# A change to a kernel

A Trainium2 kernel in raw Bass. Each change is traced through the code before it is run; then its result is given, and at the end why.

## The inputs

From the reference program:

~~~python
D_MODEL = 1024
BATCH = 1
SEQ = 256
DEPTH = 2
DEC_BATCH = 8
DEC_SEQ = 1
PAST_LEN = 256
PAGE_SIZE = 128
D_MIX = D_MODEL
HEAD_DIM = 64
GROUP_W = D_MIX // 4
C_A = GROUP_W
CONV_A_W = 31
H_B = GROUP_W // HEAD_DIM
DV_B = HEAD_DIM
DK_B = HEAD_DIM // 2
GLA_RANK = 16
GLA_TAU = 16.0
GLA_CHUNK = 64
C_C = GROUP_W
CONV_C_W = 3
H_D = GROUP_W // HEAD_DIM
DH_D = HEAD_DIM
Q_BLOCK = 128
FORGET_BIAS_INIT = 3.0
D_FF = ((8 * D_MODEL // 3 + 127) // 128) * 128
EPS = 1e-6
NEG_INF = -1e30
OFF_A = 0
N_A = 2 * C_A
OFF_B = OFF_A + N_A
N_B = 2 * H_B * DK_B + 2 * H_B * DV_B + GLA_RANK
OFF_C = OFF_B + N_B
N_C = 3 * C_C
OFF_D = OFF_C + N_C
N_D = 3 * H_D * DH_D + H_D
N_IN = OFF_D + N_D
kernel_name = 'hymba_style_conformer_gla_shortconv_fox_decoder_step'
F32 = jnp.float32
~~~

The reference program's inputs, by name, type and shape:

~~~text
x_prompt: float32 [1, 256, 1024]
x_sample: float32 [8, 1, 1024]
state_conv_a: float32 [2, 8, 30, 256]
state_gla: float32 [2, 8, 4, 32, 64]
state_conv_c: float32 [2, 8, 2, 256]
cache_k: float32 [2, 20, 128, 4, 64]
cache_v: float32 [2, 20, 128, 4, 64]
cache_logf: float32 [2, 20, 128, 4]
page_table: int32 [8, 2]
ffn1_pre_g: float32 [2, 1024]
ffn1_post_g: float32 [2, 1024]
ffn1_w_gate: float32 [2, 1024, 2816]
ffn1_w_up: float32 [2, 1024, 2816]
ffn1_w_down: float32 [2, 2816, 1024]
mix_pre_g: float32 [2, 1024]
mix_post_g: float32 [2, 1024]
w_in: float32 [2, 1024, 2836]
w_out: float32 [2, 1024, 1024]
a_conv_w: float32 [2, 31, 256]
a_conv_b: float32 [2, 256]
a_ln_g: float32 [2, 256]
a_ln_b: float32 [2, 256]
b_gate_w2: float32 [2, 16, 128]
b_gate_b: float32 [2, 128]
b_out_norm_g: float32 [2, 256]
c_conv_w: float32 [2, 3, 256]
d_forget_b: float32 [2, 4]
ffn2_pre_g: float32 [2, 1024]
ffn2_post_g: float32 [2, 1024]
ffn2_w_gate: float32 [2, 1024, 2816]
ffn2_w_up: float32 [2, 1024, 2816]
ffn2_w_down: float32 [2, 2816, 1024]
~~~

## The kernel

This version passes the check below. Parts that the changes do not touch are left out, as marked.

~~~python
from contextlib import ExitStack
import concourse.bass as bass
from concourse import mybir
F32 = mybir.dt.float32
F32R = mybir.dt.float32r
I32 = mybir.dt.int32
ALU = mybir.AluOpType
ACT = mybir.ActivationFunctionType
AX = mybir.AxisListType
P = 128
L = 2
D = 1024
TP, TD = 256, 8
NT = TP + TD
KD = D // P
FF = 2816
KF = FF // P
NPOOL, PAGE, NPAGES = 20, 128, 2
# ... lines 19 to 21 left out
H = 4
# ... lines 23 to 30 stand in the diff
UNITS = 168
GROUP = 3
LEAD = 3
DN_TILES = [8, 8, 6]
PAR = {}
# ... lines 36 to 38 left out
    PAR[_n] = _at
    _at += _w
NPAR = _at
CON = {}
# ... lines 43 to 45 left out
    CON[_n] = _at
    _at += _w
NCON = _at
LEVELS = [0, 32, 16, 8, 4, 2, 1]
YB, YC, YD, YA = 0, 2, 4, 6
PATTERN = {"gu0": 4, "dn0": 12, "in": 24, "out": 8, "gu1": 4, "dn1": 12}
# ... lines 52 to 58 stand in the diff
def decoder_kernel(nc, ins, outs, per, tally):
    with ExitStack() as ctx:
        def sb(name, shape, dt=F32, scope=ctx):
            return scope.enter_context(nc.sbuf_tensor(name, shape, dt))
        resid = sb("resid", [P, KD, NT])
        hg_hi = sb("hg_hi", [P, KD, NT], F32R)
        hg_lo = sb("hg_lo", [P, KD, NT], F32R)
        yg = sb("yg", [P, KD, NT])
        ymix = yg
        raw = sb("raw", [P, RING, COLS])
        w_hi = sb("w_hi", [P, RING, COLS], F32R)
        w_lo = sb("w_lo", [P, RING, COLS], F32R)
        par_all = sb("par_all", [P, L, NPAR])
        par = sb("par", [P, NPAR])
        gain0 = sb("gain0", [P, KD])
        con = sb("con", [P, NCON])
        biases = sb("biases", [P, 3])
        rs_y = sb("rs_y", [P, NT])
        rs_h = sb("rs_h", [P, NT])
        ln_t = sb("ln_t", [P, NT])
        y_acc = sb("y_acc", [P, NT])
        h_acc = sb("h_acc", [P, NT])
        y_sq = sb("y_sq", [P, 2, NT])
        h_sq = sb("h_sq", [P, 2, NT])
        z_t = sb("z_t", [P, 2, NT])
        with ExitStack() as scope:
            act_hi = sb("act_hi", [P, KF, NT], F32R, scope)
            act_lo = sb("act_lo", [P, KF, NT], F32R, scope)
            gate_s = sb("gate_s", [P, 2, NT], F32, scope)
# ... lines 88 to 94 stand in the diff
        lvf = lv[:, :, :].rearrange("p a b -> p (a b)")
# ... lines 96 to 101 left out
        sm = sb("sm", [P, H, 3 * P])
# ... lines 103 to 109 stand in the diff
        v_diag = state[:, :, :].rearrange("p a (b v) -> p (a b) v", v=DV)
# ... lines 111 to 132 left out
        la, bc = z_t[:, 0, :], z_t[:, 1, :]
# ... lines 134 to 140 stand in the diff
        mb = [quad[:, h * 512:(h + 1) * 512] for h in range(2, 4)]
        mb += [ctx.enter_context(nc.psum_tensor(f"mb{i}", [P, 512], F32)) for i in range(6, 8)]
        NORM = mb[3][:, 0:NT]
# ... lines 144 to 146 left out
        S = {n: ctx.enter_context(nc.semaphore(n)) for n in per}
# ... lines 148 to 152 left out
        def sig(name, times=1, n=1):
            tally[name] = tally.get(name, 0) + n * times
            return S[name], n
        def at(l, name, k):
            assert not isinstance(k, int) or k + INIT.get(name, 0) > 0, (name, k)
            return S[name], l * per[name] + k + INIT.get(name, 0)
# ... lines 159 to 166 stand in the diff
            def turn(i, reps):
                for s in range(pattern):
                    idx, ph, row = i * pattern + s + LEAD, phase, l
# ... lines 170 to 188 stand in the diff
                with eng.Fori(int(peel_first), turns - 1) as i:
                    turn(i, turns - 1 - peel_first)
            turn(turns - 1, 1)
        def pooled(phase, idx):
            return phase == "in" and idx in POOLED
        def pool_count(idx):
# ... lines 195 to 205 stand in the diff
                return
            if lead["phase"] in ("in", "out") and pooled(*turn_before(lead)):
                eng.wait_ge(*at(lead["layer"], "rest_half", pool_count(turn_before(lead)[1])))
            else:
                eng.wait_ge(S["split_done"], lead["number"] + 1)
            row = lead["row"] if isinstance(lead["row"], int) else eng.snap(lead["row"])
            eng.dma_start(raw[:, lead["slot"], 0:lead["width"]],
                          lead["weights"][bass.ds(row, 1), :, 0:lead["width"]].rearrange("a p c -> p (a c)"))\
               .then_inc(landed[lead["slot"]], 16)
        def round_unit(eng, lead, reps):
            if lead is None:
                return
# ... lines 218 to 224 stand in the diff
            if pooled(lead["phase"], lead["index"]):
                return
            w, slot = lead["width"], lead["slot"]
            eng.wait_ge(S["hi_ready"], lead["number"] + 1)
            eng.tensor_tensor(w_lo[:, slot, 0:w], raw[:, slot, 0:w], w_hi[:, slot, 0:w].bitcast(F32), ALU.subtract)\
               .then_inc(*sig("split_done", reps, 1 + pooled_just_before(lead)))
        def rest_halves(eng, l, n):
            eng.wait_ge(S["hi_ready"], l * UNITS + PHASES["in"][0] + n + 1)
            for half in range(2):
                part = slice(half * COLS // 2, (half + 1) * COLS // 2)
                eng.tensor_tensor(w_lo[:, n % RING, part], raw[:, n % RING, part], w_hi[:, n % RING, part].bitcast(F32), ALU.subtract)\
# ... lines 236 to 247 stand in the diff
                a_hi, a_lo = (w[:, slot, k * P:(k + 1) * P] for w in (w_hi, w_lo))
# ... lines 249 to 255 stand in the diff
            for k in range(KD):
                for s in range(GROUP):
                    m = widths[s]
                    if k == 0:
                        eng.wait_ge(S["split_done"], l * UNITS + PHASES[phase][0] + s + 1 + RING)
# ... lines 261 to 266 left out
                    mm = eng.matmul(out, a_lo, x_hi[:, k, :], start=False, stop=k == KD - 1)
# ... lines 268 to 271 left out
        def _(sp):
# ... lines 273 to 303 left out
            def load_values(l, e):
                page = page_row(l, e)
                if e % 8 == 0:
                    sp.wait_ge(*at(l, "d_dsc", e // 8 + 1))
                sp.dma_start(pages[:, e, :], ins["cache_v"][bass.ds(page, 1)].rearrange("a p c -> p (a c)"))\
                  .then_inc(*sig("values_in0" if e < 8 else "values_in1", n=16))
            def store(l, name, src, **kw):
                dst = outs[name][bass.ds(l, 1)]
# ... lines 312 to 318 stand in the diff
                if part == 1:
                    sp.wait_ge(*at(l, "a_in", 2))
# ... lines 321 to 332 left out
            def mix(l, n):
                if n == 13:
                    sp.wait_ge(*at(l, "d_lf", 2))
                    store(l, "pf", lf[:, 0:TP])
                    sp.dma_start(outs["sf"][bass.ds(l, 1)].rearrange("a (h b) o -> h (a b o)", h=H), lf[:, TP:NT])\
                      .then_inc(*sig("stored", n=16))
                if n == 16:
                    sp.wait_ge(*at(l, "stored", 32))
                    for b in range(TD):
                        sp.dma_start(lfn[row_of(b):row_of(b) + H, :], outs["sf"][bass.ds(l, 1)].rearrange("a (h b) o -> b h (a o)", h=H)[b],
                                     allow_slow_non_contiguous=True).then_inc(*sig("lfn_in", n=16))
                if 15 <= n < 23:
                    for e in (2 * (n - 15), 2 * (n - 15) + 1):
                        load_values(l, e)
            for l in range(L):
                for phase in ORDER:
                    def turn(i, s, reps, lead):
                        load_unit(sp, lead, reps)
# ... lines 351 to 357 stand in the diff
            sp.wait_ge(S["stored"], L * per["stored"] + INIT["stored"])
            for k in range(0, KD, 2):
                sp.wait_ge(*at(L - 1, "h_ready", 16 + k // 2 + 1))
                sp.dma_start(outs["h"][:, k:k + 2, :], resid[:, k:k + 2, :]).then_inc(setup, 16)
            sp.wait_ge(setup, 16 * (3 + KD // 2))
        @block.tensor
        def _(pe):
# ... lines 365 to 404 left out
            def after(l, **counts):
                pe.wait_ge(setup, 16 * 3)
                for name, k in counts.items():
                    pe.wait_ge(*at(l, name, k))
            def rows(i):
# ... lines 410 to 416 stand in the diff
                    k_in, q_in = qk[:, i % 2, 1, :], qk[:, i % 2, 0, :]
                if i >= 1:
                    after(l, b_msk=i)
                for c in range(4):
                    for h in range(H):
                        r, col = slice(DK * h, DK * (h + 1)), h * 512 + c // 2 * CH
                        mm = pe.matmul(quad[rows(c % 2), col:col + CH], k_in[r, c * CH:(c + 1) * CH], q_in[r, c * CH:(c + 1) * CH],
                                       start=True, stop=True)
                mm.then_inc(*sig("b_sc"))
            def transposes(bank, src, name):
                for g in range(2):
                    for j in range(2):
# ... lines 429 to 435 stand in the diff
                    mm = pe.transpose(mb[3][:, g * P:(g + 1) * P], qk[:, 1, 1, g * P:(g + 1) * P], ident)
                mm.then_inc(*sig("b_kdT"))
            def gla_updates(l):
                after(l, b_vx=2, b_msk=7)
                for j in range(2):
                    mm = pe.matmul(mb[0][:, :], const("hvt", P * 2)[:, j * P:(j + 1) * P], v_diag[:, j * TD:(j + 1) * TD, :], start=j == 0, stop=j == 1)
                mm.then_inc(*sig("b_vb"))
                after(l, b_vt=1, b_kdt=1, b_msk=7)
                for c in range(4):
                    mm = pe.matmul((ub[2], mb[1])[c % 2][:, (c // 2) * TP:(c // 2 + 1) * TP], kdt[rows(c % 2), c // 2, :], vtok[rows(c % 2), c // 2, :],
# ... lines 446 to 464 left out
            def gla_norm(l):
                after(l, b_osq=1)
                for j in range(2):
                    mm = pe.matmul(mb[j][:, 0:NT], blk, o_sq[:, j, :], start=True, stop=True)
                mm.then_inc(*sig("b_gn"))
            def conv_sum(l):
                after(l, a_tap=2 * TAPS_A, a_db=1, d_sm=4)
                for c in range(2):
                    mm = pe.matmul(ub[2][:, 0:NT], ones, ymix[:, YA + c, :], start=c == 0, stop=c == 1)
                mm.then_inc(*sig("a_sum"))
            def conv_var(l):
                after(l, a_sq=1)
                for c in range(2):
# ... lines 478 to 487 stand in the diff
                if h == 2:
# ... lines 489 to 491 left out
                for i in range(3):
                    mm = pe.transpose(fox_bank[h % 3][:, i * P:(i + 1) * P], sm[:, h, i * P:(i + 1) * P], ident)
                mm.then_inc(*sig("d_pT"))
            def fox_outputs(l):
                after(l, d_pt=4, d_vt=1, d_dt=1)
                for h in range(H):
                    out = mb[2][rows(h % 2), h // 2 * TP:(h // 2 + 1) * TP]
                    pe.matmul(out, vtok[:, 0, h * DV:(h + 1) * DV], smT[:, h, 0:TP], start=True, stop=False)
                    mm = pe.matmul(out[:, P:TP], vtok[:, 1, h * DV:(h + 1) * DV], smT[:, h, TP:3 * P], start=False, stop=True)
# ... lines 501 to 523 left out
            def decode_outputs(l, u):
                after(l, d_ptd=1, **{f"values_in{u}": 128})
                for g in range(NPAGES):
                    for v in range(4):
                        mm = pe.matmul(mb[3][32 * v:32 * v + 32, u * TP:(u + 1) * TP], ptd[:, g, 32 * v:32 * v + 32],
                                       pages[:, (4 * u + v) * NPAGES + g, :], start=g == 0, stop=g == 1)
                mm.then_inc(*sig("d_dpv"))
            def decode_gather(l):
                after(l, d_dall=1)
                for j in range(2):
                    for u in range(2):
# ... lines 535 to 541 stand in the diff
                    gla_level(l, n - 5)
                if n == 12:
                    gla_tokens(l)
                if n == 13:
                    gla_updates(l)
                if n == 15:
                    gla_outputs(l)
                if n == 16:
                    decode_scores(l, 0)
                    decode_scores(l, 1)
                if n == 17:
                    decode_new(l)
                    gla_norm(l)
                if n == 18:
                    fox_scores(l, 0)
                    fox_scores(l, 1)
                if n == 19:
                    fox_scores(l, 2)
# ... lines 560 to 566 stand in the diff
                    decode_spread(l)
                    decode_outputs(l, 0)
                if n == 22:
                    decode_outputs(l, 1)
                    for h in range(H):
                        fox_transposes(l, h)
                if n == 23:
                    conv_var(l)
                    decode_gather(l)
                    fox_outputs(l)
            def mixer(l):
# ... lines 578 to 593 stand in the diff
                    pe.wait_ge(S["split_done"], l * UNITS + PHASES["out"][0] + n + 1 + RING)
# ... lines 595 to 603 left out
        def _(act):
# ... lines 605 to 664 left out
            def after(l, **counts):
                for name, k in counts.items():
# ... lines 667 to 678 stand in the diff
                    after(l, b_kt=i - 2)
                act.activation(lv[:, 2 + i % 2, :], lv[:, i % 2, :], ACT.Exp, scale=1 / GLA_TAU).then_inc(*sig("b_E"))
# ... lines 681 to 692 stand in the diff
                    act.activation(eb[:, :], bc[:, :], ACT.Exp, scale=1 / GLA_TAU).then_inc(*sig("b_eb"))
                    level_decays(l, 1)
                if 6 <= n <= 11:
# ... lines 696 to 702 stand in the diff
                if n == 13:
                    after(l, b_vT=1)
                    act.activation(vtok[:, :, :].rearrange("p a b -> p (a b)"), mb[2][:, :], ACT.Copy).then_inc(*sig("b_vt"))
# ... lines 706 to 712 stand in the diff
                        for i in range(2):
                            spots = qd[:, 258 * j + i:258 * j + i + 264].rearrange("p (u x) -> p u x", u=2)[:, :, 0:128:32]
                            act.activation(spots[rows(i)], proj[rows(i), DQ + j, TP:NT].rearrange("p (u v) -> p u v", u=2), ACT.Copy)\
# ... lines 716 to 773 left out
            def probabilities(l, h):
                after(l, d_pT=h + 1)
                act.activation(smT[:, h, :], fox_bank[h % 3][:, 0:3 * P], ACT.Copy).then_inc(*sig("d_pt"))
            def mixer(l):
                def inp(i, s, reps, lead):
                    if s >= 1:
# ... lines 780 to 786 stand in the diff
                    if n == 0:
# ... lines 788 to 794 stand in the diff
            act.wait_ge(started, 4)
            for k in range(KD):
# ... lines 797 to 809 left out
        def _(dve):
# ... lines 811 to 857 left out
            def after(l, **counts):
                for name, k in counts.items():
                    dve.wait_ge(*at(l, name, k))
            def log_sigmoid(l, out, x, bias, minus, name):
                dve.tensor_scalar(out, x, bias, 0.0, ALU.add, ALU.min).then_inc(*sig(name))
                after(l, **{name: 1})
                dve.tensor_tensor(out, out, minus, ALU.subtract).then_inc(*sig(name))
            def level_exponents(l, i):
# ... lines 866 to 868 left out
                if i == 7:
                    b, out = (t.rearrange("p (n m) -> p n m", m=CH) for t in (bc[:, 0:TP], out))
                    dve.tensor_tensor(out, b[:, :, CH - 1:CH].to_broadcast([P, TP // CH, CH]), b, ALU.subtract).then_inc(*sig("b_D"))
# ... lines 872 to 874 left out
                mid = b[:, :, 0, m - 1:m].to_broadcast([P, TP // (2 * m), m])
# ... lines 876 to 882 stand in the diff
                dve.tensor_tensor(qk[:, i % 2, first:, :], proj[:, BQ + first:BK + 1, 0:TP],
                                  lv[:, 2 + i % 2, :].unsqueeze(1).to_broadcast([P, 2 - first, TP]), ALU.mult).then_inc(*sig("b_kt"))
# ... lines 885 to 890 left out
                    dve.tensor_tensor(out, found, mask, ALU.mult).then_inc(*sig("b_msk"))
                else:
                    dve.copy_predicated(out, mask.bitcast(I32), found).then_inc(*sig("b_msk"))
            def conv_taps(l, first, last):
                for t in range(first, last):
                    for c in range(2):
                        k = 2 * t + c
                        y, x, w = taps_sum[:, c * TP:(c + 1) * TP], a_pad[:, c, t:t + TP], par[:, PAR["acw"] + c * TAPS_A + t:PAR["acw"] + c * TAPS_A + t + 1]
                        if t == 0:
                            after(l, b_msk=7)
                            dve.tensor_scalar(y, x, w, par[:, PAR["acb"] + c:PAR["acb"] + c + 1], ALU.mult, ALU.add).then_inc(*sig("a_tap"))
                        else:
                            after(l, a_tap=k - 1)
                            out = ymix[:, YA + c, 0:TP] if t == TAPS_A - 1 else y
# ... lines 905 to 914 stand in the diff
                    after(l, b_z=1, b_sp=3)
                    log_sigmoid(l, la[:, :], mb[2][:, 0:NT], par[:, PAR["ba"]:PAR["ba"] + 1], soft[:, :], "b_la")
                    after(l, b_la=2)
                    dve.tensor_tensor_scan(bc[:, 0:TP], const("rst", TP), la[:, 0:TP], 0.0, ALU.mult, ALU.add).then_inc(*sig("b_bc"))
                    dve.tensor_copy(bc[:, TP:NT], la[:, TP:NT]).then_inc(*sig("b_bc"))
# ... lines 920 to 924 left out
                    level_keys(l, n - 4)
# ... lines 926 to 938 stand in the diff
                if n == 13:
                    after(l, past=PAST, b_eb=1)
                    dve.tensor_tensor(st[:, :, :], st[:, :, :], eb[:, TP:NT].unsqueeze(2).to_broadcast([P, TD, DV]), ALU.mult).then_inc(*sig("b_sde"))
                    dve.tensor_tensor(qe[:, :], proj[:, BQ, 0:TP], eb[:, 0:TP], ALU.mult).then_inc(*sig("b_qe"))
                if n == 14:
# ... lines 944 to 950 left out
                    for c in range(1, 4):
                        if c > 1:
                            after(l, b_S=c - 1)
                        dve.scalar_tensor_tensor(state[:, c, :], state[:, c - 1, :], eb[:, (c + 1) * CH - 1:(c + 1) * CH], state[:, c, :],
                                                 ALU.mult, ALU.add).then_inc(*sig("b_S"))
                    after(l, b_kvd=1, b_sde=1)
                    dve.tensor_tensor(st[:, :, :], st[:, :, :], st_tmp[:, :, :], ALU.add).then_inc(*sig("b_sd"))
                    after(l, b_sd=1)
# ... lines 959 to 965 stand in the diff
                        r = slice(CH * i, CH * (i + 1))
                        dve.tensor_tensor(spots[r, 0, i, :, :, :], proj[r, DQ:DQ + 2, TP:NT].rearrange("p j (u v) -> p j u v", u=2),
                                          proj[r, DKK:DKK + 2, TP:NT].rearrange("p j (u v) -> p j u v", u=2), ALU.mult).then_inc(*sig("d_pm"))
                if n == 17:
                    after(l, past=PAST, lfn_in=128)
                    dve.tensor_tensor_scan(tail[:, :], const("ones", TP), lfp[:, :], 0.0, ALU.mult, ALU.add).then_inc(*sig("d_ct"))
# ... lines 972 to 1003 left out
                if n == 20:
# ... lines 1005 to 1012 left out
                    dve.tensor_tensor(ymix[:, YB:YB + 2, :], ymix[:, YB:YB + 2, :], o_rs[:, :, :], ALU.mult).then_inc(*sig("b_y"))
                if n == 21:
                    short_conv(l, 0)
                if n == 22:
                    after(l, a_sum=1)
# ... lines 1018 to 1024 stand in the diff
# ... lines 1025 to 1038 left out
            def behind(l, n):
                if n in TAPS:
                    conv_taps(l, *TAPS[n])
                if n == 21:
                    for h in range(H):
                        after(l, d_ex=2 * h + 2)
                        dve.reciprocal(stats[:, 2, h::H], stats[:, 1, h::H]).then_inc(*sig("d_ri"))
                        after(l, d_ri=h + 1)
                        for b, part in ((0, slice(0, P)), (1, slice(P, 3 * P))):
                            dve.tensor_scalar(sm[:, h, part], sm[:, h, part], stats[:, 2, b * H + h:b * H + h + 1], None, ALU.mult).then_inc(*sig("d_pn"))
# ... lines 1049 to 1055 stand in the diff
                after(l, **{name: 3})
                done = ("c_t", "c_t1")[c]
                for t in range(TAPS_C):
                    for y_t, z_t1 in ((y[:, 0:TP], z[:, t:t + TP]), (y[:, TP:NT], z_dec[:, c, :, t])):
                        if t == 0:
                            dve.tensor_scalar(y_t, z_t1, w[t], None, ALU.mult).then_inc(*sig(done))
                        else:
                            dve.scalar_tensor_tensor(y_t, z_t1, w[t], y_t, ALU.mult, ALU.add).then_inc(*sig(done))
# ... lines 1064 to 1070 stand in the diff
                    dve.wait_ge(*at(l, "ym_hi", k + 1))
# ... lines 1072 to 1076 left out
            def mixer(l):
                def evacuate(n):
                    m = IN_WIDTH[n]
                    dve.wait_ge(S["unit_done"], l * UNITS + PHASES["in"][0] + n + 1 + RING)
                    dve.tensor_tensor(proj[0:m, n, :], unit_bank(n)[0:m, 0:NT], rs_h[0:m, :], ALU.mult).then_inc(*sig("proj"))
                def inp(i, s, reps, lead):
                    if s <= GROUP:
# ... lines 1084 to 1100 stand in the diff
                boundary(l, 1)
            dve.memset(biases[:, 0:1], EPS).then_inc(started, 1)
            dve.memset(biases[:, 1:2], LN_HALF).then_inc(started, 1)
            dve.memset(biases[:, 2:3], 1.0).then_inc(started, 1)
# ... lines 1105 to 1156 left out
            def after(l, **counts):
                for name, k in counts.items():
                    pool.wait_ge(*at(l, name, k))
# ... lines 1160 to 1206 left out
    sb = r["sb"].reshape(L, H, DK, TD, DV).transpose(0, 3, 1, 2, 4)
# ... lines 1208 to 1217 left out
PERS = {
    "past": 304, "keys_in": 256, "stored": 192, "lfn_in": 128, "values_in0": 128, "values_in1": 128, "unit_done":
    168, "h_sum": 3, "y_sum": 3, "b_z": 1, "b_sc": 7, "b_vT": 1, "b_kdT": 1, "b_vb": 1, "b_kv": 1, "d_dsc": 2,
    "b_o": 1, "b_od": 1, "d_new": 1, "d_qd": 4, "d_dpn": 1, "d_dg": 1, "d_dall": 1, "d_sc": 4, "d_vT": 1, "b_gn": 1, "d_dpT": 1, "d_dpv": 2,
    "a_sum": 1, "d_pT": 4, "a_var": 1, "d_o": 1, "hi_ready": 168, "rh_ready": 6, "silu_ready": 44, "act_hi": 44,
    "y_sq": 24, "y_scaled": 24, "ry_ready": 6, "hg_hi": 24, "h_sq": 24, "b_qs": 1, "b_sp": 3, "b_eb": 1, "b_E":
# ... lines 1224 to 1230 stand in the diff
    "a_in": 2, "b_vx": 2, "b_sde": 1, "b_gs": 1, "b_sd": 1, "a_dp": 2,
# ... lines 1232 to 1236 left out
def kernel(**inputs):
# ... lines 1238 to 1243 left out
    for f in (0, 1):
# ... lines 1245 to 1249 left out
        a[f"w_dn{f}"] = np.ascontiguousarray(dn.reshape(L * KD, P, 3, COLS).transpose(0, 2, 1, 3)).reshape(L * 24, P, COLS)
    order = {YA: 0, YB: 2, YC: 4, YD: 6}
    rows = [order[t - t % 2] + t % 2 for t in range(KD)]
# ... lines 1253 to 1268 stand in the diff
    par = np.zeros((P, L, NPAR), f32)
    def put(name, x, off=0):
        par[0:x.shape[0], :, PAR[name] + off:PAR[name] + off + x.shape[2]] = x
# ... lines 1272 to 1278 left out
    put("acb", tiles(g["a_conv_b"]))
    put("alg", tiles(g["a_ln_g"]))
    put("alb", tiles(g["a_ln_b"]))
# ... lines 1282 to 1288 stand in the diff
    con = np.zeros((P, NCON), f32)
    def const(name, x):
        con[0:x.shape[0], CON[name]:CON[name] + x.shape[1]] = x
# ... lines 1292 to 1297 left out
    s, t = p[:, None] % CH, np.arange(CH)[None, :]
    masks = [(s == t) if m == 0 else (s // (2 * m) == t // (2 * m)) & (s % (2 * m) < m) & (t % (2 * m) >= m) for m in LEVELS]
# ... lines 1300 to 1306 stand in the diff
    const("heads", (used & (head == np.arange(2 * P)[None, :] // DV)).astype(f32))
    const("dec", (used & (seq == np.arange(TD)[None, :])).astype(f32))
# ... lines 1309 to 1319 left out
~~~

## The check

Each version is built for the chip and then run in the instruction-level simulator with its race detector on. The run must end, and the outputs must be finite and agree with the reference within bounds. A version can fail by a data race, a semaphore race, a deadlock, NaN or inf, wrong values, a read of memory that it has not written, or a refusal by the build. The simulator fills memory that was never written with NaN and refuses most reads of bytes that still belong to an earlier tile.

## Change 1, to the kernel above

~~~diff
--- before.py
+++ after.py
@@ -23,8 +23,10 @@
 DK, DV, CH = 32, 64, 64
 GLA_TAU = 16.0
 COLS = KD * P
-ALR, FG, BQ, BK, AG, BG, AV, BV, DQ, DKK, DVV, CC, CX, CB = 0, 1, 2, 3, 4, 6, 8, 10, 12, 14, 16, 18, 19, 22
-IN_WIDTH = [16, 4] + [P] * 22
+ALR, FG, BQ, BK, AG, BG, AV, BV, DQ, DKK, DVV, CC, CX, CB = 0, 0, 1, 2, 3, 5, 7, 9, 11, 13, 15, 17, 18, 21
+IN_UNITS = 23
+FG_ROWS = slice(32, 36)
+IN_WIDTH = [FG_ROWS.stop] + [P] * (IN_UNITS - 1)
 RING = 4
 PHASES = {"gu0": (0, 44), "dn0": (44, 24), "in": (68, 24), "out": (92, 8), "gu1": (100, 44), "dn1": (144, 24)}
 ORDER = list(PHASES)
@@ -52,7 +54,7 @@
 PAST = 16 * (3 + TD * NPAGES)
 STORES = 12
 WARM = 8
-POOLED = tuple(range(14, 24))
+POOLED = tuple(range(13, 23))
 TAPS = {12: (0, 2), 13: (2, 7), 15: (7, 12), 16: (12, 16), 17: (16, 20), 18: (20, 23), 19: (23, 27), 20: (27, 31)}
 INIT = {"split_done": RING, "unit_done": RING, "gu_read": 4, "y_scaled": 2, "silu_ready": 2, "act_ready": 2, "act_lo": 2,
         "hg_hi": 8, "h_sq": 8, "h_acc": 9, "hg_ready": 8, "y_acc": 1, "y_sum": 1, "stored": 3}
@@ -88,7 +90,7 @@
             up_s = sb("up_s", [P, 2, NT], F32, scope)
             silu_s = sb("silu_s", [P, 2, NT], F32, scope)
             act_s = sb("act_s", [P, 2, NT], F32, scope)
-        proj = sb("proj", [P, 24, NT])
+        proj = sb("proj", [P, IN_UNITS, NT])
         ym_hi = sb("ym_hi", [P, KD, NT], F32R)
         ym_lo = sb("ym_lo", [P, KD, NT], F32R)
         lv = sb("lv", [P, 6, TP])
@@ -103,7 +105,7 @@
         smT = sb("smT", [P, H, 3 * P])
         smT_flat = smT[:, :, :].rearrange("p a b -> p (a b)")
         a_prod = smT_flat[:, 0:2 * TD * TAPS_A].rearrange("p (c b t) -> p c b t", c=2, b=TD)
-        lft = ln_t[0:H, :]
+        lft = ln_t[FG_ROWS, :]
         vtok = sb("vtok", [P, 2, TP])
         kdt = sb("kdt", [P, 2, P])
         state = sb("state", [P, H, H * DV])
@@ -134,7 +136,7 @@
         soft, eb = h_sq[:, 0, :], h_sq[:, 1, :]
         a_rs = h_sq[:, 0, :]
         a_sqr = sg
-        lf, cf = y_sq[0:H, 0, :], y_sq[0:H, 1, :]
+        lf, cf = y_sq[FG_ROWS, 0, :], y_sq[FG_ROWS, 1, :]
         ub = [ctx.enter_context(nc.psum_tensor(f"ub{i}", [P, 512], F32)) for i in range(2)]
         quad = ctx.enter_context(nc.psum_tensor("quad", [P, H * 512], F32))
         ub += [quad[:, h * 512:(h + 1) * 512] for h in range(2)]
@@ -159,8 +161,17 @@
         def const(name, cols, part=P):
             return con[0:part, CON[name]:CON[name] + cols]
         ident, ones, blk = const("ident", P), const("ones", P), const("blk", P)
+        sel = con[FG_ROWS, CON["sel"]:CON["sel"] + H * P]
         def tile_of(tiles, n):
             return tiles[:, n, :] if isinstance(n, int) else tiles[:, bass.ds(n, 1), :].rearrange("p a c -> p (a c)")
+        def no_unit(phase, idx):
+            return phase == "in" and idx == IN_UNITS
+        def counted(phase, idx):
+            return 2 if phase == "in" and idx == IN_UNITS - 1 else 1
+        def empty_turns(layer, phase, slot):
+            if slot != IN_UNITS % RING:
+                return 0
+            return layer + (phase in ("out", "gu1", "dn1"))
         def steps(eng, phase, l, body, pattern=4, peel_first=False):
             first, n = PHASES[phase]
             turns = n // pattern
@@ -170,19 +181,19 @@
                     if reps == 1 and idx >= n:
                         ph, idx = ORDER[(ORDER.index(phase) + 1) % len(ORDER)], idx - n
                         row = l + 1 if phase == "dn1" else l
+                    if row == L or no_unit(ph, idx):
+                        body(i, s, reps, None)
+                        continue
                     width = DN_TILES[(s + LEAD) % 3] * P if ph.startswith("dn") else COLS
                     if ph.startswith("dn") and ph != phase:
                         width = DN_TILES[idx % 3] * P
                     if ph == "in":
                         width = KD * IN_WIDTH[idx]
-                    if row == L:
-                        body(i, s, reps, None)
-                        continue
                     body(i, s, reps, dict(
                         index=idx, phase=ph, layer=row,
                         weights=ins["w_" + ph], row=row * PHASES[ph][1] + idx, width=width,
                         slot=(s + LEAD) % RING, number=l * UNITS + first + i * pattern + s + LEAD,
-                        turn=l * (UNITS // RING) + first // RING + i * (pattern // RING) + (s + LEAD) // RING))
+                        turn=l * (UNITS // RING) + first // RING + i * (pattern // RING) + (s + LEAD) // RING - empty_turns(row, ph, (s + LEAD) % RING)))
             if peel_first:
                 turn(0, 1)
             if turns > 1 + peel_first:
@@ -195,11 +206,12 @@
             return 2 * POOLED.index(idx) + 2
         def turn_before(lead):
             if lead["phase"] == "out" and lead["index"] < RING:
-                return "in", lead["index"] + PHASES["in"][1] - RING
+                back = lead["index"] + PHASES["in"][1] - RING
+                return "in", back if back < IN_UNITS else back - RING
             return lead["phase"], lead["index"] - RING
         def pooled_just_before(lead):
             if lead["phase"] == "out":
-                return len(POOLED) if lead["index"] == 0 else 0
+                return len(POOLED) + PHASES["in"][1] - IN_UNITS if lead["index"] == 0 else 0
             return 0
         def load_unit(eng, lead, reps):
             if lead is None:
@@ -218,7 +230,7 @@
             w, slot = lead["width"], lead["slot"]
             eng.wait_ge(landed[slot], (lead["turn"] + 1) * 16)
             eng.wait_ge(S["unit_done"], lead["number"] + 1)
-            eng.activation(w_hi[:, slot, 0:w], raw[:, slot, 0:w], ACT.Copy).then_inc(*sig("hi_ready", reps))
+            eng.activation(w_hi[:, slot, 0:w], raw[:, slot, 0:w], ACT.Copy).then_inc(*sig("hi_ready", reps, counted(lead["phase"], lead["index"])))
         def rest_unit(eng, lead, reps):
             if lead is None:
                 return
@@ -236,12 +248,13 @@
                    .then_inc(*sig("rest_half"))
         def fourth_unit(l, phase):
             first = PHASES[phase][0]
-            return dict(index=3, phase=phase, layer=l, width=COLS, slot=3, number=l * UNITS + first + 3, turn=l * (UNITS // RING) + first // RING)
+            return dict(index=3, phase=phase, layer=l, width=COLS, slot=3, number=l * UNITS + first + 3,
+                        turn=l * (UNITS // RING) + first // RING - empty_turns(l, phase, 3))
         def final(l, q):
             return q == 2 and l == L - 1
         def first_unit(s):
             return dict(index=s, phase="gu0", layer=0, weights=ins["w_gu0"], row=s, width=COLS, slot=s, number=s, turn=0)
-        def multiply_unit(eng, out, slot, x_hi, x_lo, tiles, k0, first, last, reps, ready=None):
+        def multiply_unit(eng, out, slot, x_hi, x_lo, tiles, k0, first, last, reps, ready=None, count=1):
             for k in range(tiles):
                 if ready:
                     ready(k0 + k)
@@ -249,7 +262,7 @@
                 eng.matmul(out, a_hi, x_hi[:, k0 + k, :], start=(first and k == 0), stop=False)
                 eng.matmul(out, a_hi, x_lo[:, k0 + k, :], start=False, stop=False)
                 mm = eng.matmul(out, a_lo, x_hi[:, k0 + k, :], start=False, stop=(last and k == tiles - 1))
-            mm.then_inc(*sig("unit_done", reps))
+            mm.then_inc(*sig("unit_done", reps, count))
         def unit_bank(n):
             return ub[n if n < 4 else n % 2]
         def multiply_first(eng, l, phase, x_hi, x_lo, banks, widths, ready, count):
@@ -312,7 +325,7 @@
                 sp.dma_start(dst.rearrange("a p c -> p (a c)"), src, **kw).then_inc(*sig("stored", n=16))
             def store_states(l, part):
                 if part == 0:
-                    sp.wait_ge(*at(l, "proj", 18))
+                    sp.wait_ge(*at(l, "proj", 17))
                     store(l, "kv", proj[:, DKK:DKK + 4, :].rearrange("p a b -> p (a b)"))
                     sp.wait_ge(*at(l, "b_sd", 1))
                     store(l, "sb", st[:, :, :].rearrange("p a b -> p (a b)"))
@@ -351,7 +364,7 @@
                         if phase == "dn0":
                             load_past(l, s)
                         if phase == "in":
-                            mix(l, s)
+                            mix(l, s + 1)
                         if phase == "gu1" and isinstance(i, int) and i == 0:
                             store_states(l, s)
                     steps(sp, phase, l, turn, 24 if phase == "dn0" else PATTERN[phase], peel_first=phase == "gu1")
@@ -410,7 +423,7 @@
                 return slice(CH * i, CH * (i + 1))
             def gla_level(l, i):
                 if i == 0:
-                    after(l, b_qs=1, proj=4)
+                    after(l, b_qs=1, proj=3)
                     k_in, q_in = proj[:, BK, :], proj[:, BQ, :]
                 else:
                     after(l, b_kt=i)
@@ -429,7 +442,7 @@
                         mm = pe.transpose(bank[:, (2 * g + j) * P:(2 * g + j + 1) * P], src[:, j, g * P:(g + 1) * P], ident)
                 mm.then_inc(*sig(name))
             def gla_tokens(l):
-                after(l, proj=12)
+                after(l, proj=11)
                 transposes(mb[2], proj[:, BV:BV + 2, :], "b_vT")
                 after(l, b_kt=7)
                 for g in range(2):
@@ -478,10 +491,10 @@
                     mm = pe.matmul(ub[3][:, 0:NT], ones, a_sqr[:, c, :], start=c == 0, stop=c == 1)
                 mm.then_inc(*sig("a_var"))
             def fox_scores(l, h):
-                after(l, d_qm=2, d_cf=2, proj=16, b_rs=2, b_og=3)
+                after(l, d_qm=2, d_cf=2, proj=15, b_rs=2, b_og=3)
                 for out, q0, n in ((fox_bank[h][:, 0:P], 0, P), (fox_bank[h][:, P:3 * P], P, TP)):
                     pe.matmul(out, qm[:, h, q0:q0 + P], proj[:, DKK + h // 2, 0:n], start=True, stop=False)
-                    mm = pe.matmul(out, const("sel", H * P, H)[:, h * P:(h + 1) * P], cf[:, 0:n], start=False, stop=True)
+                    mm = pe.matmul(out, sel[:, h * P:(h + 1) * P], cf[:, 0:n], start=False, stop=True)
                 mm.then_inc(*sig("d_sc"))
             def fox_transposes(l, h):
                 after(l, d_pn=2 * h + 2)
@@ -535,7 +548,7 @@
                         mm = pe.matmul(mb[3][:, TD * j:TD * (j + 1)], d_all[:, u, j * P:(j + 1) * P], const("dec", TD), start=u == 0, stop=u == 1)
                 mm.then_inc(*sig("d_dg"))
             def mix(l, n):
-                if n == 3:
+                if n == 4:
                     after(l, proj=1)
                     pe.matmul(mb[2][:, 0:NT], par[0:16, PAR["wa2"]:PAR["wa2"] + P], proj[0:16, ALR, :], start=True, stop=True).then_inc(*sig("b_z"))
                 if 5 <= n <= 11:
@@ -560,7 +573,7 @@
                     fox_scores(l, 3)
                 if n == 20:
                     decode_back(l)
-                    after(l, proj=18, d_sm=4)
+                    after(l, proj=17, d_sm=4)
                     transposes(mb[2], proj[:, DVV:DVV + 2, :], "d_vT")
                 if n == 21:
                     conv_sum(l)
@@ -578,16 +591,16 @@
                 multiply_first(pe, l, "in", hg_hi, hg_lo, ub, IN_WIDTH, "hg_ready", 0)
                 pe.wait_ge(*at(l, "h_acc", 9))
                 pe.matmul(NORM, ones, h_acc[:, :], start=True, stop=True).then_inc(*sig("h_sum"))
-                for n in range(GROUP, 24):
+                for n in range(GROUP, IN_UNITS):
                     if pooled("in", n):
                         pe.wait_ge(*at(l, "rest_half", pool_count(n)))
                     else:
                         pe.wait_ge(S["split_done"], l * UNITS + PHASES["in"][0] + n + 1 + RING)
                     if n >= 4:
                         pe.wait_ge(*at(l, "proj", {4: 1, 5: 2}.get(n, n - 1)))
-                    multiply_unit(pe, unit_bank(n)[:, 0:NT], n % RING, hg_hi, hg_lo, KD, 0, True, True, 1)
-                    mix(l, n)
-                pe.wait_ge(*at(l, "proj", 24))
+                    multiply_unit(pe, unit_bank(n)[:, 0:NT], n % RING, hg_hi, hg_lo, KD, 0, True, True, 1, count=counted("in", n))
+                    mix(l, n + 1)
+                pe.wait_ge(*at(l, "proj", IN_UNITS))
                 pe.wait_ge(*at(l, "d_pt", 4))
                 multiply_first(pe, l, "out", ym_hi, ym_lo, ub, [P] * GROUP, "ym_ready", 0)
                 for n in range(GROUP, KD):
@@ -667,12 +680,12 @@
                     act.wait_ge(*at(l, name, k))
             def rows(i):
                 return slice(CH * i, CH * (i + 1))
-            def softplus(l, out, x, bias, name):
+            def softplus(l, out, x, bias, one, name):
                 act.activation(out, x, ACT.Abs, bias=bias).then_inc(*sig(name))
                 after(l, **{name: 1})
                 act.activation(out, out, ACT.Exp, scale=-1.0).then_inc(*sig(name))
                 after(l, **{name: 2})
-                act.activation(out, out, ACT.Ln, bias=biases[0:out.shape[0], 2:3]).then_inc(*sig(name))
+                act.activation(out, out, ACT.Ln, bias=one).then_inc(*sig(name))
             def level_decays(l, i):
                 after(l, b_D=2 * i if i < 7 else 13)
                 if i >= 3:
@@ -681,12 +694,12 @@
             def mix(l, n):
                 if n == 4:
                     after(l, b_z=1)
-                    softplus(l, soft[:, :], mb[2][:, 0:NT], par[:, PAR["ba"]:PAR["ba"] + 1], "b_sp")
+                    softplus(l, soft[:, :], mb[2][:, 0:NT], par[:, PAR["ba"]:PAR["ba"] + 1], biases[:, 2:3], "b_sp")
                 if n == 7:
+                    after(l, proj=1)
+                    softplus(l, lft[:, :], proj[FG_ROWS, FG, :], par[FG_ROWS, PAR["bf"]:PAR["bf"] + 1], biases[FG_ROWS, 2:3], "d_sp")
+                if n == 3:
                     after(l, proj=2)
-                    softplus(l, lft[:, :], proj[0:H, FG, :], par[0:H, PAR["bf"]:PAR["bf"] + 1], "d_sp")
-                if n == 3:
-                    after(l, proj=3)
                     act.activation(proj[:, BQ, :], proj[:, BQ, :], ACT.Copy, scale=DK ** -0.5).then_inc(*sig("b_qs"))
                 if n == 5:
                     after(l, b_bc=2)
@@ -696,7 +709,7 @@
                     level_decays(l, n - 4)
                 if n == 8:
                     act.preload_act_table(ACT.Sigmoid)
-                    after(l, proj=8)
+                    after(l, proj=7)
                     act.activation(proj[:, AG:AG + 2, :], proj[:, AG:AG + 2, :], ACT.Sigmoid).then_inc(*sig("a_sg"))
                     act.activation(sg[:, :, :], proj[:, BG:BG + 2, :], ACT.Sigmoid).then_inc(*sig("b_sg"))
                     act.preload_act_table_set("natural_log_exp_and_others")
@@ -706,7 +719,7 @@
                     after(l, b_kdT=1)
                     act.activation(kdt[:, :, :].rearrange("p a b -> p (a b)"), mb[3][:, 0:TP], ACT.Copy).then_inc(*sig("b_kdt"))
                 if n == 14:
-                    after(l, proj=14, d_qz=1)
+                    after(l, proj=13, d_qz=1)
                     for i in range(2):
                         act.activation(qm[rows(i), i::2, :], proj[rows(i), DQ:DQ + 2, :], ACT.Copy).then_inc(*sig("d_qm"))
                     for j in range(2):
@@ -780,7 +793,7 @@
                         round_unit(act, lead, reps)
                     if s == 1:
                         input_norm(l, 1)
-                    mix(l, s)
+                    mix(l, s + 1)
                 steps(act, "in", l, inp, 24)
                 def outp(i, n, reps, lead):
                     round_unit(act, lead, reps)
@@ -788,7 +801,6 @@
                         act.preload_act_table_set("natural_log_exp_and_others")
                     act.wait_ge(S["unit_done"], l * UNITS + PHASES["out"][0] + n + 1 + RING)
                     output_tile(l, 1, n, ub[n % 4], n % 2, reps)
-                mix(l, 24)
                 steps(act, "out", l, outp, 8)
                 boundary(l, 1)
             act.preload_act_table_set("natural_log_exp_and_others")
@@ -876,7 +888,7 @@
                 dve.tensor_tensor(out[:, :, 0, :], mid, b[:, :, 0, :], ALU.subtract).then_inc(*sig("b_D"))
                 dve.tensor_tensor(out[:, :, 1, :], b[:, :, 1, :], mid, ALU.subtract).then_inc(*sig("b_D"))
             def level_keys(l, i):
-                after(l, b_E=i, proj=4, b_qs=1)
+                after(l, b_E=i, proj=3, b_qs=1)
                 if i >= 3:
                     after(l, b_sc=i - 1)
                 first = 0 if i < 7 else 1
@@ -905,10 +917,10 @@
                             dve.scalar_tensor_tensor(out, x, w, y, ALU.mult, ALU.add).then_inc(*sig("a_tap"))
             def mix(l, n):
                 if n == 9:
-                    after(l, d_sp=3, proj=2)
-                    log_sigmoid(l, lf[:, :], proj[0:H, FG, :], par[0:H, PAR["bf"]:PAR["bf"] + 1], lft[:, :], "d_lf")
+                    after(l, d_sp=3, proj=1)
+                    log_sigmoid(l, lf[:, :], proj[FG_ROWS, FG, :], par[FG_ROWS, PAR["bf"]:PAR["bf"] + 1], lft[:, :], "d_lf")
                     after(l, d_lf=2)
-                    dve.tensor_tensor_scan(cf[:, 0:TP], const("ones", TP, H), lf[:, 0:TP], 0.0, ALU.mult, ALU.add).then_inc(*sig("d_cf"))
+                    dve.tensor_tensor_scan(cf[:, 0:TP], con[FG_ROWS, CON["ones"]:CON["ones"] + TP], lf[:, 0:TP], 0.0, ALU.mult, ALU.add).then_inc(*sig("d_cf"))
                     after(l, d_cf=1)
                     dve.tensor_scalar(cf[:, 0:TP], cf[:, 0:TP], -8.0, None, ALU.mult).then_inc(*sig("d_cf"))
                 if n == 4:
@@ -926,13 +938,13 @@
                 if 5 <= n <= 10:
                     level_exponents(l, n - 3)
                 if n == 11:
-                    after(l, a_sg=1, a_z=1, proj=10)
+                    after(l, a_sg=1, a_z=1, proj=9)
                     dve.tensor_tensor(a_pad[:, :, TAPS_A - 1:], proj[:, AV:AV + 2, 0:TP], proj[:, AG:AG + 2, 0:TP], ALU.mult).then_inc(*sig("a_in"))
                     after(l, past=PAST)
                     dve.tensor_tensor(a_dec[:, :, :, TAPS_A - 1], proj[:, AV:AV + 2, TP:NT], proj[:, AG:AG + 2, TP:NT], ALU.mult)\
                        .then_inc(*sig("a_in"))
                 if n == 12:
-                    after(l, proj=12)
+                    after(l, proj=11)
                     for j in range(2):
                         dve.tensor_tensor(v_diag[:, j * TD:(j + 1) * TD, :], proj[:, BV + j, TP:NT].unsqueeze(2).to_broadcast([P, TD, DV]),
                                           const("lvm", CH).unsqueeze(1).to_broadcast([P, TD, CH]), ALU.mult).then_inc(*sig("b_vx"))
@@ -959,7 +971,7 @@
                     dve.tensor_tensor(st_tmp[:, :, :], st[:, :, :], proj[:, BQ, TP:NT].unsqueeze(2).to_broadcast([P, TD, DV]), ALU.mult)\
                        .then_inc(*sig("b_prod"))
                 if n == 16:
-                    after(l, proj=16)
+                    after(l, proj=15)
                     dve.wait_ge(zeroed, 1)
                     spots = pm[:, :].rearrange("p (v x u j i) -> p x i j u v", v=4, x=4, u=2, j=2)
                     for i in range(2):
@@ -1018,7 +1030,7 @@
                     for c in range(2):
                         dve.scalar_tensor_tensor(ymix[:, YA + c, :], ub[2][:, 0:NT], -1.0 / 256, ymix[:, YA + c, :], ALU.mult, ALU.add)\
                            .then_inc(*sig("a_cen"))
-                    after(l, d_dpn=1, proj=18)
+                    after(l, d_dpn=1, proj=17)
                     dve.tensor_tensor(d_tmp[:, :].rearrange("p (j b) -> p j b", j=2), mb[2][:, 0:2 * TD].rearrange("p (j b) -> p j b", j=2),
                                       proj[:, DVV:DVV + 2, TP:NT], ALU.mult).then_inc(*sig("d_dt"))
                     short_conv(l, 1)
@@ -1049,7 +1061,7 @@
             def short_conv(l, c):
                 z, y, name = z_pad[:, c, :], ymix[:, YC + c, :], ("c_z", "c_z1")[c]
                 w = [par[:, PAR["ccw"] + c * TAPS_C + t:PAR["ccw"] + c * TAPS_C + t + 1] for t in range(TAPS_C)]
-                after(l, b_y=1, proj=20 + 2 * c)
+                after(l, b_y=1, proj=19 + 2 * c)
                 dve.memset(z[:, 0:2], 0.0).then_inc(*sig(name))
                 dve.tensor_tensor(z[:, 2:], proj[:, CC + 2 * c, 0:TP], proj[:, CX + 2 * c, 0:TP], ALU.mult).then_inc(*sig(name))
                 dve.tensor_tensor(z_dec[:, c, :, 2], proj[:, CC + 2 * c, TP:NT], proj[:, CX + 2 * c, TP:NT], ALU.mult).then_inc(*sig(name))
@@ -1064,7 +1076,7 @@
                     after(l, **{done: 2 * t + 2})
             def short_gate(l, c):
                 y = ymix[:, YC + c, :]
-                after(l, proj=23 + c)
+                after(l, proj=22 + c)
                 dve.tensor_tensor(y, y, proj[:, CB + c, :], ALU.mult).then_inc(*sig(("c_y", "c_y1")[c]))
             def rest_mixed(l, first):
                 for k in (first, first + 1):
@@ -1084,17 +1096,15 @@
                         rest_unit(dve, lead, reps)
                     if s == 1:
                         dve.wait_ge(*at(l, "rh_ready", 4))
-                    if s == 12:
+                    if s == 11:
                         after(l, b_sc=7, b_msk=6)
                     if s >= 1:
                         evacuate(s - 1)
-                    mix(l, s)
+                    mix(l, s + 1)
                     if s > GROUP:
                         rest_unit(dve, lead, reps)
-                    behind(l, s)
+                    behind(l, s + 1)
                 steps(dve, "in", l, inp, 24)
-                evacuate(23)
-                mix(l, 24)
                 for first in (YC, YD, YA):
                     rest_mixed(l, first)
                 steps(dve, "out", l, lambda i, s, reps, lead: rest_unit(dve, lead, reps), 8)
@@ -1224,7 +1234,7 @@
     7, "d_sp": 3, "a_sg": 1, "b_sg": 1, "b_vt": 1, "b_kdt": 1, "d_qm": 2, "b_og": 3, "b_osq": 1,
     "d_dex": 1, "d_vt": 1, "d_ptd": 1, "b_rs": 4, "d_ex": 8, "ym_hi": 8, "a_sq": 1, "d_pt": 4, "a_rsd": 2,
     "d_y": 1, "a_y": 2, "split_done": 168, "par_ready": 1, "gu_read": 88, "z_ready": 24, "h_ready": 24,
-    "hg_ready": 24, "proj": 24, "b_la": 2, "b_bc": 2, "b_D": 13, "b_kt": 7, "b_msk": 7, "d_lf": 2, "d_cf": 2,
+    "hg_ready": 24, "proj": 23, "b_la": 2, "b_bc": 2, "b_D": 13, "b_kt": 7, "b_msk": 7, "d_lf": 2, "d_cf": 2,
     "a_tap": 62, "rest_half": 20, "b_kvm": 2, "b_S": 3, "b_kvd": 1, "b_prod": 1, "d_ct": 3, "a_dr": 1, "a_db": 1,
     "d_ds": 2, "d_dmx": 1, "d_sm": 4, "d_dri": 1, "d_dp": 2, "d_mx": 2, "b_t": 2, "b_y": 1, "d_ri": 4, "d_pn": 8, "ym_ready": 8, "a_cen": 2, "a_nrm": 1, "c_z1": 3, "c_t1": 6, "c_y1": 1, "d_dt": 1, "d_dy": 1,
     "act_ready": 44, "act_lo": 44, "y_acc": 24, "h_acc": 27, "a_z": 1, "d_qz": 1, "b_qe": 1,
@@ -1253,16 +1263,20 @@
     a["w_out"] = packed(g["w_out"].reshape(L, KD, P, D)[:, rows].reshape(L, D, D), KD, KD)
     w = g["w_in"]
     off_b, off_c, off_d = 512, 512 + 784, 512 + 784 + 768
-    at = {ALR: off_b + 768, FG: off_d + 768, BQ: off_b, BK: off_b + 128, AV: 0, AV + 1: 128, AG: 256, AG + 1: 384,
+    at = {BQ: off_b, BK: off_b + 128, AV: 0, AV + 1: 128, AG: 256, AG + 1: 384,
           BG: off_b + 512, BG + 1: off_b + 640, BV: off_b + 256, BV + 1: off_b + 384}
     for i in range(6):
         at[DQ + i] = off_d + i * P
     for c in range(2):
         at[CB + c], at[CC + 2 * c], at[CX + 2 * c] = (off_c + (2 * i + c) * P for i in range(3))
     win = np.zeros((L, 24, P, COLS), f32)
-    for n in range(24):
+    cols = np.zeros((L, D, IN_WIDTH[0]), f32)
+    cols[:, :, 0:16], cols[:, :, FG_ROWS] = w[:, :, off_b + 768:off_b + 784], w[:, :, off_d + 768:off_d + 772]
+    for n in range(IN_UNITS):
         m = IN_WIDTH[n]
-        win[:, n, :, 0:KD * m] = w[:, :, at[n]:at[n] + m].reshape(L, KD, P, m).transpose(0, 2, 1, 3).reshape(L, P, KD * m)
+        if n:
+            cols = w[:, :, at[n]:at[n] + m]
+        win[:, n, :, 0:KD * m] = cols.reshape(L, KD, P, m).transpose(0, 2, 1, 3).reshape(L, P, KD * m)
     a["w_in"] = win.reshape(L * 24, P, COLS)
     def tiles(x):
         return x.reshape(L, -1, P).transpose(2, 0, 1)
@@ -1282,7 +1296,7 @@
     put("ba", tiles(g["b_gate_b"]))
     put("bng", tiles(g["b_out_norm_g"]))
     put("ccw", g["c_conv_w"].reshape(L, TAPS_C, 2, P).transpose(3, 0, 2, 1).reshape(P, L, 6))
-    put("bf", g["d_forget_b"].T.reshape(H, L, 1))
+    par[FG_ROWS, :, PAR["bf"]] = g["d_forget_b"].T
     put("wa2", g["b_gate_w2"].transpose(1, 0, 2))
     a["par"] = par
     a["gain0"] = np.ascontiguousarray(tiles(g["ffn1_pre_g"])[:, 0])
@@ -1300,7 +1314,7 @@
     const("lvm", np.concatenate(masks, 1).astype(f32))
     const("rst", np.broadcast_to((np.arange(TP) % CH != 0).astype(f32), (P, TP)))
     const("hv", (p[:, None] // DK == np.arange(H * DV)[None, :] // DV).astype(f32))
-    const("sel", (np.arange(H)[:, None] == np.arange(H * P)[None, :] // P).astype(f32))
+    con[FG_ROWS, CON["sel"]:CON["sel"] + H * P] = ((np.arange(H)[:, None] == np.arange(H * P)[None, :] // P).astype(f32))
     const("hvt", np.concatenate([2 * j + p[:, None] // DV == p[None, :] // DK for j in range(2)], 1).astype(f32))
     r = p[:, None]
     used, head, u, seq = r % 32 < 2 * H, r % H, r // H % 2, r // H % 2 * 4 + r // 32
~~~

### Trace

1. The hunks in order.
- Constants: `ALR` and `FG` share unit 0 (width 36, forget rows 32:36); other indices drop by one; `IN_UNITS = 23`; `PHASES["in"]` stays (68, 24).
- `POOLED` 13..22; `proj` 23 tiles; `lft`, `lf`, `cf`, `sel` on partitions 32:36.
- New `no_unit`, `counted`, `empty_turns`; `steps` gives no lead for index 23, `turn` is reduced.
- `turn_before`, `pooled_just_before`, `round_unit`, `fourth_unit`, `multiply_unit`: counts on `hi_ready`, `split_done`, `unit_done`, `landed`.
- SP: `proj` wait 17; `mix(l, s + 1)`.
- PE: `proj` waits lowered; `b_z` block moves to n == 4; loop to 23; `mix(l, n + 1)`.
- ACT: `softplus` takes `one`; waits lowered; `mix(l, s + 1)`; trailing `mix(l, 24)` removed.
- DVE: the same; guard to `s == 11`; `evacuate(23)` and `mix(l, 24)` removed.
- `PERS["proj"]` 23; host packs unit 0, `bf`, `sel` at rows 32:36.

2. Do the per-layer totals hold? `hi_ready`: 22 + 2 = 24 for "in", total 168. `unit_done`: unit 22 counts 2, total 168. `split_done`: 13 unpooled units, then out 0 adds `1 + pooled_just_before` = 1 + 10 + 1 = 12; 25 for numbers 68..92, as before (14 + 11). `rest_half` 20; `evacuate(s - 1)` for s = 1..23 gives 23. All match `PERS`.

3. Does `landed` agree? Slot 3 loses the load of number 91. Layer 0, in 19 (number 87): turn 21, wait 352, minus `empty_turns` 0. Out 3 (number 95): 23 − 1 = 22, wait 368, the next load. Layer 1 gu0 index 3 (number 171): 42 − 1 = 41. Layer 1 out 3 (263): 65 − 2 = 63; slot 3 loads up to it are 66 − 2 = 64, wait 1024. The slot `(s + LEAD) % RING` is an int, so the test also works inside `Fori`.

4. Slot reuse around the hole. Out 0..2: `back` = 20, 21, 22, waits `rest_half` 16, 18, 20. Out 3: `back` = 23 becomes 19, `pool_count` 14, the last reader of `raw` slot 3. Those halves wait `hi_ready`, so ACT's read is covered too. `round_unit` for out 2 waits `unit_done` ≥ 95, out 3 ≥ 96; with INIT 4 the value is 94 after unit 21 and 96 after unit 22. Both thresholds are met by that single increment.

5. Unit 13 is newly pooled and the GpSimd loop is left out; what it iterates over is not guessed. Its consumers use `POOLED`: PE waits `rest_half` 2 at n = 13, SP lead 17 waits 2, lead 16 waits `split_done` ≥ 85 = 4 + 68 + 13. `hi_ready` waits for 13..22 are 82..91; 91 is passed at the jump 90 → 92.

6. Are the `proj` waits right? Tile t is complete at count t + 1. BQ 1 → 2; BK 2 → 3; BG+1 = 6 → 7; AV+1 = 8 → 9; BV+1 = 10 → 11; DQ+1 = 12 → 13; DKK+1 = 14 → 15; DVV+1 = 16 → 17; CX + 2c = 18, 20 → 19, 21; CB + c → 22, 23; FG 0 → 1. Every printed wait fits.

7. PSUM reuse by units. Banks: 0..3 to `ub[0..3]`, then `n % 2`. Unit 4 waits `proj` 1 (unit 0, `ub[0]`), unit 5 waits 2, unit 6 waits 5 (unit 4), unit 22 waits 21. `ub[2]` and `ub[3]` are `quad` banks 0 and 1, last held by units 2 and 3, and `evacuate(3)` raises `proj` to 4.

8. Does `gla_level(l, 0)` collide with `evacuate(3)`? It writes `quad[..., h * 512 + ...]` for h = 0..3, including `ub[3]`. Its wait is now `proj=3`, and it runs at mix n = 5, after unit 4, whose wait is `proj` 1. Before, `proj=4` covered `evacuate(3)` directly. `b_qs=1` comes from ACT mix n = 3 after `proj=2`, which does not help. PE's wait for unit 4 is `split_done` ≥ 68 + 4 + 1 + 4 = 77, raised by DVE `rest_unit` of lead index 4, at s = 1, before `evacuate(0)`. `evacuate(3)` is issued at s = 4. PE's mix n = 4 waits `proj=1` only. No printed PE wait reaches `proj` 4 before level 0.

9. Is there an indirect chain? On DVE: s = 3 runs `evacuate(2)` (count 3), then mix n = 4, `after(l, b_z=1, b_sp=3)`, `log_sigmoid`, the scan; s = 4 then runs `evacuate(3)`. PE after unit 3 issues `b_z`, runs unit 4, and enters level 0 once `proj` = 3 and `b_qs` = 1. `b_qs` is raised at ACT s = 2; its `round_unit` waits only on `unit_done` of unit 1, and lead 4's at s = 1 on unit 0. So PE can write `ub[3]` with `start=True` while unit 3 (AG) has not yet been read out. The two accesses share a bank and bytes: h = 1 writes columns 512..639 of `quad` on all partitions, and `evacuate(3)` reads `ub[3][0:128, 0:264]`. The Trainium skill's "PSUM — Partial Sum Buffer" says a TensorE write and a VectorE read in one bank and quadrant collide unless a semaphore separates them. This is a race.

10. A second collision sits beside it. Level 0 at h = 2 writes `mb[0]` and h = 3 `mb[1]`; `mb[2]`, which holds `b_z`, is a separate tensor, so that read is untouched. `ub[2]` is read by `evacuate(2)`, covered by `proj=3`. Only `ub[3]` is exposed.

11. Legality of the moved rows. `log_sigmoid` reads `proj`, `par`, `lf`, `lft`, all from partition 32; the scan's `con[FG_ROWS, ...]` and `lf` too, so the inputs share a start partition. The matmul takes `sel` and `cf` both at 32, a legal row position by the Trainium skill's "TensorE: Matmul & The Clock Gate". It accumulates into the bank written by a full-height matmul; whether that counts as a different row tile, the Trainium skill does not say, and it comes at n = 18, later than level 0. `evacuate(0)` writes `proj[0:36, 0]`; rows 16..31 come from zero weights; the host writes `bf` and `sel` at 32:36.

12. Deadlock in the shifted schedule? DVE mix 4 (s = 3) needs `b_z`, issued after unit 3, which needs `split_done` of lead 3 and `proj` 1, both earlier. The guard `b_sc=7` at s = 11 is met by PE mix 11 after unit 10, which needs `proj` 9. ACT and DVE reach `mix(l, 24)` at s = 23, DVE after `evacuate(22)`. No cycle shows.

13. Weighing. Counts, slots and operands close. The lowered wait `proj=3` in `gla_level` follows BK correctly but drops the only printed ordering between `evacuate(3)` reading `ub[3]` and the level-0 matmuls overwriting it. The edge is missing on every schedule, in layer 0, ahead of the `sel` matmul. The forecast is a data race on that PSUM bank.

Verdict before the run: it fails with a data race (chance of passing: 6 in 100).

### Result

The version failed with a data race.

~~~text
PsumBankConflict: PSUM bank conflict (core 0): DVE READ(quad) and the earlier PE WRITE(quad) both use PSUM bank 3, partitions 0-31, and nothing orders them: the earlier instruction is PE instruction #1727 and engine DVE is only synchronized with PE instructions through #1693.
Prior Instruction I-3340 :  PE Matmult out=[dt.float32@quad_set+576:[[2048, 64], [1, 64]]] in=[dt.float32@proj_set+194696:[[6072, 32], [1, 64]], dt.float32@proj_set+194960:[[6072, 32], [1, 64]]] start_tensor_calc=True stop_tensor_calc=True tile_size=(32, 64) tile_position=(32, 0) 
Current Instruction I-11542 : DVE TensorTensor wait:S[unit_done]>=76 out=[dt.float32@proj_set+792:[[6072, 128], [1, 264]]] in=[dt.float32@quad_set+512:[[2048, 128], [1, 264]], dt.float32@rs_h_set:[[264, 128], [1, 264]]] op=AluOpType.mult  update:S[proj]++1
~~~

## Trying a fix

Steps 8 and 9 found it: `unit_done>=76` is layer 0's `evacuate(3)`, and PE's write at `quad+576` is level 0's h = 1 matmul. The `proj=3` in `gla_level` must return to 4. `level_keys` writes no PSUM and keeps 3.

~~~diff
--- before.py
+++ after.py
@@ -424,5 +424,5 @@
             def gla_level(l, i):
                 if i == 0:
-                    after(l, b_qs=1, proj=3)
+                    after(l, b_qs=1, proj=4)
                     k_in, q_in = proj[:, BK, :], proj[:, BQ, :]
                 else:
~~~

`proj` reaches 4 only when `evacuate(3)` has read `ub[3]`, so level 0 follows that read. No cycle appears: DVE's mix 4 before it needs `b_z`, which PE issues after unit 3, ahead of level 0. No total changes. The remaining risk is a second fault that this early stop hid, mainly in the left-out GpSimd loop that newly takes unit 13, or in the shifted later steps. Passing is likely. Chance of passing: 80 in 100.

The patched version passed the check.

The run shows that with `proj=4` the check finds no race; the patched version was not run on a chip. The patch cures the fault. It orders all level-0 matmuls after `evacuate(3)`, although only those with h = 1 touch `ub[3]`; a wait just before the first of these would also serve, but in this loop order only one matmul (c = 0, h = 0) comes before it. The packed unit stays. The forecast's worry over the GpSimd loop was a guess at left-out lines.

## Why change 1 failed

The deciding rule is the one that step 9 cites: a semaphore must keep two engines apart on one PSUM bank and quadrant. Before the change, `proj=4` did two jobs in `gla_level`: it covered BK in tile 3 and the read of `ub[3]`, because tile 3 was also unit 3. Renumbering split the two. A chip could be harmed too, depending on timing (not run): AG values overwritten, or a bank collision with wrong reads.

The trace in hindsight. The forecast was right. Steps 8 and 9 decided it, naming the pair in the message.

Step 9, "`round_unit` waits only on `unit_done` of unit 1": false; it also waits on `landed[slot]`, a DMA that gives no order against `evacuate(3)`.

Step 10, "A second collision sits beside it": false; as the step itself ends, only `ub[3]` is exposed.

Step 12, "`b_z`, issued after unit 3, which needs ... `proj` 1": the `proj=1` wait belongs to the `b_z` block, since unit 3 has no `proj` wait (`if n >= 4`).

Step 5 rested on the left-out GpSimd loop. The patched version keeps it and the `sel` matmul doubted in step 11, so both clear the simulator. Between the full-height matmul and the `sel` matmul the clean run shows no more than queue order, and the row-tile question on a chip is not run.

To carry over. When tile indices are renumbered and waits on an evacuation counter are lowered to match, check each wait for a second duty: freeing an aliased PSUM bank that the waiting engine is about to write. List the last unit held in every bank written and see that the new wait, or another wait ahead of the write, still orders the write after that unit's evacuation.
